# A change to a kernel

A Trainium2 kernel in Tile. Each change is traced through the code before it is run; then its result is given, and at the end why.

## The inputs

From the reference program:

~~~python
D_MODEL = 1024
BATCH = 1
SEQ = 256
DEPTH = 2
HEAD_DIM = 64
A_HEADS = 8
A_WIDTH = A_HEADS * HEAD_DIM
B_WIDTH = 512
C_GROUPS = 4
C_WIDTH = 512
D_HEADS = 8
D_WIDTH = D_HEADS * HEAD_DIM
MOBA_BLOCK = 256
MOBA_TOPK = 3
MOBA_Q_CHUNK = 128
CONV_K = 31
SGU_CHUNK = 128
SB_Q_BLOCK = 128
D_FF = 2816
ROPE_THETA = 10000.0
RMS_EPS = 1e-6
LN_EPS = 1e-5
N_EVEN = (DEPTH + 1) // 2
N_ODD = DEPTH // 2
AB_IN = 3 * A_WIDTH + 2 * B_WIDTH
CD_IN = 2 * C_WIDTH + 3 * D_WIDTH
kernel_name = "hybrid_moba_conv_gmlp_stickbreak_trunk"
_first_inputs = setup_inputs
_narrow_inputs = setup_inputs
_drawn_inputs = setup_inputs
def setup_inputs(seed: int = 0) -> dict:
    key = jax.random.key(seed)
    ks = jax.random.split(key, 17)
    f32 = jnp.float32
    nrm = lambda k, shape, s: jax.random.normal(k, shape, f32) * s
    return {
        'x': jax.random.normal(ks[0], (BATCH, SEQ, D_MODEL), f32),
        'norm_g': 1.0 + nrm(ks[1], (DEPTH, 6, D_MODEL), 0.02),
        'ffn_w_gate': nrm(ks[2], (DEPTH, 2, D_MODEL, D_FF), D_MODEL ** -0.5),
        'ffn_w_up': nrm(ks[3], (DEPTH, 2, D_MODEL, D_FF), D_MODEL ** -0.5),
        'ffn_w_down': nrm(ks[4], (DEPTH, 2, D_FF, D_MODEL), D_FF ** -0.5),
        'ab_w_in': nrm(ks[5], (N_EVEN, D_MODEL, AB_IN), D_MODEL ** -0.5),
        'ab_w_out': nrm(ks[6], (N_EVEN, A_WIDTH + B_WIDTH, D_MODEL), (A_WIDTH + B_WIDTH) ** -0.5),
        'conv_w': nrm(ks[7], (N_EVEN, CONV_K, B_WIDTH), CONV_K ** -0.5),
        'conv_b': nrm(ks[8], (N_EVEN, B_WIDTH), 0.02),
        'conv_ln_g': 1.0 + nrm(ks[9], (N_EVEN, B_WIDTH), 0.02),
        'conv_ln_b': nrm(ks[10], (N_EVEN, B_WIDTH), 0.02),
        'cd_w_in': nrm(ks[11], (N_ODD, D_MODEL, CD_IN), D_MODEL ** -0.5),
        'cd_w_out': nrm(ks[12], (N_ODD, C_WIDTH + D_WIDTH, D_MODEL), (C_WIDTH + D_WIDTH) ** -0.5),
        'sgu_ln_g': 1.0 + nrm(ks[13], (N_ODD, C_WIDTH), 0.02),
        'sgu_ln_b': nrm(ks[14], (N_ODD, C_WIDTH), 0.02),
        'sgu_w': nrm(ks[15], (N_ODD, C_GROUPS, SGU_CHUNK, SGU_CHUNK), SGU_CHUNK ** -0.5),
        'sgu_b': 1.0 + nrm(ks[16], (N_ODD, C_GROUPS, SGU_CHUNK), 0.02),
    }
def setup_inputs(seed=0):
    import zlib
    import numpy as np
    out = dict(_first_inputs(seed))
    spreads = {}
    factors = {}
    for name, (base, spread) in spreads.items():
        noise = np.random.default_rng([zlib.crc32(name.encode()), seed]).standard_normal(out[name].shape)
        drawn = base * np.exp(spread * noise) if base else spread * noise
        out[name] = __import__('jax').numpy.asarray(drawn.astype(out[name].dtype))
    for name, factor in factors.items():
        out[name] = (out[name] * factor).astype(out[name].dtype)
    return out
def setup_inputs(seed=0):
    out = dict(_narrow_inputs(seed))
    wider = {'conv_ln_g': 3.53, 'conv_ln_b': 3.83, 'sgu_ln_g': 12.0, 'sgu_ln_b': 12.0, 'sgu_b': 9.97}
    for name, times in wider.items():
        mean = out[name].mean()
        out[name] = (mean + times * (out[name] - mean)).astype(out[name].dtype)
    return out
def setup_inputs(seed=0):
    import zlib
    import numpy as np
    out = dict(_drawn_inputs(seed))
    spreads = {}
    factors = {}
    for name, (base, spread) in spreads.items():
        noise = np.random.default_rng([zlib.crc32(name.encode()), seed]).standard_normal(out[name].shape)
        drawn = base * np.exp(spread * noise) if base else spread * noise
        out[name] = __import__('jax').numpy.asarray(drawn.astype(out[name].dtype))
    for name, factor in factors.items():
        out[name] = (out[name] * factor).astype(out[name].dtype)
    return out
~~~

## The kernel

This version passes the check below.

~~~python
import math
from contextlib import ExitStack
import numpy as np
import concourse.bass as bass
import concourse.tile as tile
from concourse import mybir
from concourse._compat import with_exitstack
F32 = mybir.dt.float32
F32R = mybir.dt.float32r
BF16 = mybir.dt.bfloat16
AF = mybir.ActivationFunctionType
ALU = mybir.AluOpType
AX = mybir.AxisListType
P = 128
D = 1024
KD = D // P
FF = 2816
FC = 256
NFC = FF // FC
NH = 8
HD = 64
CW = 512
TAPS = 31
PAD = TAPS - 1
NEG = -1e30
PRE_SCALE = 1.0 / 32.0
NW = 9
NRAW = 5
LAG = 2.4
PAIRS = ((2, 3), (5, 6), (8, 9))
SIDE, EARLY = 13, 5
C_ID, C_ONES, C_MEAN, C_CAUSW, C_ROPE, C_MNEG, C_MSTRICT = 0, 128, 256, 384, 512, 768, 1024
C_KEEP, C_END = 768, 1280
def f32v(ap):
    return ap.bitcast(F32)
@with_exitstack
def trunk(ctx, tc, x, norm_g, w_gate, w_up, w_down, ab_in, ab_out, conv_w, conv_b, conv_g, conv_bb,
          cd_in, cd_out, sgu_g, sgu_b, sgu_w, sgu_bs, consts, out):
    nc = tc.nc
    cp = ctx.enter_context(tc.tile_pool(name="cp", bufs=1))
    wp = ctx.enter_context(tc.tile_pool(name="wp", bufs=1))
    sp = ctx.enter_context(tc.tile_pool(name="sp", bufs=1))
    pp = ctx.enter_context(tc.tile_pool(name="pp", bufs=1, space=bass.MemoryType.PSUM))
    def ps_acc(name, t):
        return pp.tile([P, 512], F32, tag=f"acc{t}", name=name, bufs=2)
    def ps_mm(name):
        return pp.tile([P, 512], F32, tag="mm", name=name, bufs=2)
    def ps_tr(name):
        return pp.tile([P, 512], F32, tag="tr", name=name, bufs=2)
    xs = [cp.tile([P, D], F32, name=f"x{t}") for t in range(2)]
    cst = cp.tile([P, C_KEEP], F32, name="cst")
    ident = cst[:, C_ID:C_ID + P]
    ones = cst[:, C_ONES:C_ONES + P]
    meanw = cst[:, C_MEAN:C_MEAN + P]
    causw = cst[:, C_CAUSW:C_CAUSW + P]
    mhalf = cp.tile([P, 1], F32, name="mhalf")
    nc.gpsimd.memset(mhalf, -0.5)
    early = cp.tile([P, 1], F32, name="early")
    nc.scalar.activation(early, mhalf, AF.Silu)
    def prep(loads, name):
        return split_raw(load(loads, name), name)
    def load(loads, name):
        raw = wp.tile([P, 2048], F32, tag="raw", name=f"raw_{name}", bufs=NRAW)
        for dst, src in loads(raw):
            nc.sync.dma_start(dst, src)
        return raw
    def split_raw(raw, name):
        units = []
        for u in range(2):
            hi = wp.tile([P, 1024], F32R, tag="hi", name=f"hi{u}_{name}", bufs=NW)
            lo = wp.tile([P, 1024], F32R, tag="lo", name=f"lo{u}_{name}", bufs=NW)
            r = raw[:, u * 1024:(u + 1) * 1024]
            nc.scalar.activation(hi, r, AF.Copy)
            nc.vector.tensor_tensor(lo, r, f32v(hi), op=ALU.subtract)
            units.append((hi, lo))
        return units
    def halves(t):
        return [(xs[t][:, o:o + 512], x[0, t * P:(t + 1) * P, o:o + 512]) for o in (0, 512)]
    def prep_gu(l, j, c):
        units = []
        for half in range(2):
            def loads(raw):
                v = raw.rearrange("p (k g f) -> p k g f", k=4, g=2)
                rows = slice(half * 512, half * 512 + 512)
                cols = slice(c * FC, (c + 1) * FC)
                if (l, j, c) == (0, 0, 0):
                    pairs = [(v[:, k:k + 2, g, :], w[l, j, half * 512 + k * P:half * 512 + (k + 2) * P, cols].rearrange("(k p) f -> p k f", p=P))
                             for k in (0, 2) for g, w in ((0, w_gate), (1, w_up))]
                    return pairs[:2] + halves(1) + pairs[2:] if half == 0 else pairs
                return [(v[:, :, g, :], w[l, j, rows, cols].rearrange("(k p) f -> p k f", p=P))
                        for g, w in ((0, w_gate), (1, w_up))]
            units += prep(loads, f"gu{l}{j}_{c}_{half}")
        return [(hi[:, o:o + 512], lo[:, o:o + 512]) for hi, lo in units for o in (0, 512)]
    def load_block(l, j, c, half):
        def loads(raw):
            v = raw.rearrange("p (k g f) -> p k g f", k=4, g=2)
            return [(v[:, :, g, :], w[l, j, half * 512:half * 512 + 512, c * FC:(c + 1) * FC].rearrange("(k p) f -> p k f", p=P))
                    for g, w in ((0, w_gate), (1, w_up))]
        return load(loads, f"b{l}{j}_{c}_{half}")
    def prep_in(w, c, name):
        units = []
        for half in range(2):
            def loads(raw):
                v = raw.rearrange("p (k f) -> p k f", k=4)
                return [(v, w[0, half * 512:half * 512 + 512, c * 512:(c + 1) * 512].rearrange("(k p) f -> p k f", p=P))]
            units += prep(loads, f"{name}_{c}_{half}")
        return [(hi[:, o:o + 512], lo[:, o:o + 512]) for hi, lo in units for o in (0, 512)]
    def prep_rows(w, r0, name):
        def loads(raw):
            v = raw.rearrange("p (k f) -> p k f", k=2)
            return [(v, w[r0:r0 + 256, :].rearrange("(k p) f -> p k f", p=P))]
        return prep(loads, name)
    def mm3(ps, xh, xl, wh, wl, first, last):
        nc.tensor.matmul(ps, xh, wh, start=first, stop=False)
        nc.tensor.matmul(ps, xh, wl, start=False, stop=False)
        nc.tensor.matmul(ps, xl, wh, start=False, stop=last)
    def transposes(src, name, n=4):
        ps = ps_tr(name)
        for i in range(n):
            nc.tensor.transpose(ps[:, i * P:(i + 1) * P], src[:, i * P:(i + 1) * P], ident)
        return ps
    def split(ps, hi, lo):
        nc.scalar.activation(hi, ps, AF.Copy)
        nc.vector.tensor_tensor(lo, ps, f32v(hi), op=ALU.subtract)
    def xT_tiles(t, name):
        hi = sp.tile([P, KD, P], F32R, tag=f"xh{t}", name=f"xh{t}_{name}")
        lo = sp.tile([P, KD, P], F32R, tag=f"xl{t}", name=f"xl{t}_{name}")
        return hi, lo
    def in_turn(dst, src):
        tc.keep_in_program_order(nc.sync.dma_start(dst, src))
    def row_of(row, n):
        return bass.AP(tensor=row.tensor, offset=row.offset, ap=[[0, P], [1, n]])
    def g_row(l, i):
        g = sp.tile([P, D], F32, tag="g", name=f"g{l}_{i}", bufs=1)
        in_turn(g, row_of(norm_g[l, i], D))
        return g
    def rstd_of(s, eps, name):
        v = sp.tile([P, 2], F32, tag="rv", name=f"v_{name}", bufs=4)
        nc.vector.tensor_scalar(v[:, 0:1], s[:, 0:1], s[:, 1:2], eps, op0=ALU.add, op1=ALU.add)
        nc.gpsimd.tensor_tensor(v[:, 1:2], v[:, 0:1], mhalf, op=ALU.pow)
        return v[:, 1:2]
    def ffn_norm(t, gi, name, r=None):
        hi, lo = xT_tiles(t, name)
        if r is None:
            s = sp.tile([P, 2], F32, tag="rs", name=f"s2_{name}{t}", bufs=4)
            for j in range(2):
                junk = sp.tile([P, 512], F32, tag="y", name=f"j2{j}_{name}{t}", bufs=2)
                nc.scalar.activation(junk, xs[t][:, j * 512:(j + 1) * 512], AF.Square, scale=PRE_SCALE, accum_out=s[:, j:j + 1])
            r = rstd_of(s, 1e-6, f"p{name}{t}")
        whole = []
        for j in range(2):
            y = sp.tile([P, 512], F32, tag="y", name=f"y{j}_{name}{t}", bufs=2)
            nc.scalar.activation(y, xs[t][:, j * 512:(j + 1) * 512], AF.Copy, scale=r)
            ps = transposes(y, f"xT{j}_{name}{t}")
            a = sp.tile([P, 512], F32, tag="tok", name=f"a{j}_{name}{t}", bufs=4)
            gk = gT[:, gi * KD + 4 * j:gi * KD + 4 * j + 4, None].to_broadcast([P, 4, P])
            nc.vector.tensor_tensor(a.rearrange("p (a b) -> p a b", b=P), ps.rearrange("p (a b) -> p a b", b=P), gk, op=ALU.mult)
            split(a, hi[:, 4 * j:4 * j + 4].rearrange("p a b -> p (a b)"), lo[:, 4 * j:4 * j + 4].rearrange("p a b -> p (a b)"))
            whole.append(a)
        return hi, lo, None, whole
    def pre_norm(t, gi, name):
        s = sp.tile([P, 2], F32, tag="rs", name=f"s2_{name}{t}", bufs=4)
        hi, lo = xT_tiles(t, name) if gi else [sp.tile([P, KD, P], F32R, tag=tag, name=f"{tag}_{name}{t}", bufs=1) for tag in (("S1", "S2"), ("S3", "tg"))[t]]
        for j in range(2):
            ps = transposes(xs[t][:, j * 512:(j + 1) * 512], f"xT{j}_{name}{t}")
            y = sp.tile([P, 512], F32, tag="y", name=f"y{j}_{name}{t}", bufs=2)
            gk = gT[:, gi * KD + 4 * j:gi * KD + 4 * j + 4, None].to_broadcast([P, 4, P])
            nc.vector.tensor_tensor(y.rearrange("p (a b) -> p a b", b=P), ps.rearrange("p (a b) -> p a b", b=P), gk, op=ALU.mult)
            split(y, hi[:, 4 * j:4 * j + 4].rearrange("p a b -> p (a b)"), lo[:, 4 * j:4 * j + 4].rearrange("p a b -> p (a b)"))
        for j in range(2):
            c = slice(j * 512, (j + 1) * 512)
            junk = sp.tile([P, 512], F32, tag="y", name=f"j2{j}_{name}{t}", bufs=2)
            nc.scalar.activation(junk, xs[t][:, c], AF.Square, scale=PRE_SCALE, accum_out=s[:, j:j + 1])
        return hi, lo, rstd_of(s, 1e-6, f"p{name}{t}"), None
    def post_norm(t, acc, g, half, name, last=False):
        sc = PRE_SCALE * (2.0 if half else 1.0)
        eps = 1e-6 * (4.0 if half else 1.0)
        s = sp.tile([P, 2], F32, tag="rs", name=f"s1_{name}{t}", bufs=4)
        tg = sp.tile([P, D], F32, tag="tg", name=f"tg_{name}{t}", bufs=1)
        for j in range(2):
            junk = sp.tile([P, 512], F32, tag="y", name=f"j1{j}_{name}{t}", bufs=2)
            nc.scalar.activation(junk, acc[j], AF.Square, scale=sc, accum_out=s[:, j:j + 1])
        r = rstd_of(s, eps, f"q{name}{t}")
        for j in range(2):
            nc.vector.tensor_tensor(tg[:, j * 512:(j + 1) * 512], acc[j], g[:, j * 512:(j + 1) * 512], op=ALU.mult)
        n = 4 if last else 2
        for j in range(n):
            c = slice(j * D // n, (j + 1) * D // n)
            nc.vector.scalar_tensor_tensor(xs[t][:, c], tg[:, c], r, xs[t][:, c], op0=ALU.mult, op1=ALU.add)
            if last:
                nc.sync.dma_start(out[0, t * P:(t + 1) * P, c], xs[t][:, c])
    def rows_product(t, acc, hi, lo, kts, units, first, last):
        for j in range(2):
            for i, kt in enumerate(kts):
                wh, wl = units[i]
                mm3(acc[j], hi[:, kt, :], lo[:, kt, :], wh[:, j * 512:(j + 1) * 512], wl[:, j * 512:(j + 1) * 512],
                    first and i == 0, last and i == len(kts) - 1)
    def ffn(l, j, pre, tail, hooks=()):
        gu_u, dn_u, hT, acc = {}, {}, {}, {}
        def both(_, c):
            gu_u[c] = prep_gu(l, j, c)
            if 1 not in pre:
                pre[1] = pre_norm(1, 0, "l0f0")
            ps = [ps_mm(f"gu{l}{j}_{t}_{c}") for t in range(2)]
            for u in range(0, KD, 2):
                for t in range(2):
                    for k in (u, u + 1):
                        mm3(ps[t], pre[t][0][:, k, :], pre[t][1][:, k, :], *gu_u[c][k], k == 0, k == KD - 1)
            for t in range(2):
                gated(t, c, ps[t])
            if (l, j, c) == (0, 0, 0):
                for t in range(2):
                    pre[t] = ffn_norm(t, 0, "l0n", pre[t][2])
        def GU(t, c):
            if c not in gu_u:
                gu_u[c] = prep_gu(l, j, c)
            hi, lo = pre[t][0:2]
            ps = ps_mm(f"gu{l}{j}_{t}_{c}")
            for k in range(KD):
                wh, wl = gu_u[c][k]
                mm3(ps, hi[:, k, :], lo[:, k, :], wh, wl, k == 0, k == KD - 1)
            gated(t, c, ps)
        def gated(t, c, ps):
            r = pre[t][2]
            sg = sp.tile([P, FC], F32, tag="p", name=f"sg{l}{j}_{t}_{c}", bufs=2)
            nc.scalar.activation(sg, ps[:, 0:FC], AF.Silu, scale=1.0 if r is None else r)
            h = sp.tile([P, FC], F32, tag="pts", name=f"h{l}{j}_{t}_{c}", bufs=2)
            if r is None:
                nc.vector.tensor_tensor(h, ps[:, FC:2 * FC], sg, op=ALU.mult)
            else:
                nc.vector.scalar_tensor_tensor(h, ps[:, FC:2 * FC], r, sg, op0=ALU.mult, op1=ALU.mult)
            hT[t, c] = h
        def T(t, c):
            h = hT[t, c]
            ps = transposes(h, f"hT{l}{j}_{t}_{c}", 2)
            d = sp.tile([P, 4, P], F32R, tag=("qT", "kT")[t], name=f"hs{l}{j}_{t}_{c}", bufs=2)
            hi, lo = d[:, 0:2, :], d[:, 2:4, :]
            split(ps[:, 0:FC], hi.rearrange("p a b -> p (a b)"), lo.rearrange("p a b -> p (a b)"))
            hT[t, c] = (hi, lo)
        def Dn(t, c):
            if c not in dn_u:
                dn_u[c] = prep_rows(w_down[l, j], c * FC, f"dn{l}{j}_{c}")
            if c == 0:
                acc[t] = [ps_acc(f"f{l}{j}_{t}_{i}", t) for i in range(2)]
            hi, lo = hT[t, c]
            rows_product(t, acc[t], hi, lo, (0, 1), dn_u[c], c == 0, c == NFC - 1)
            if c == NFC - 1:
                tail(t, acc[t])
        first = (l, j) == (0, 0)
        pairs = PAIRS
        S = {}
        def sums():
            (a11, a12), (a21, a22) = pre[0][3], pre[1][3]
            for n, dst, x, y, op in ((1, a22, a21, a22, ALU.add), (3, a21, a11, a21, ALU.subtract),
                                     (2, a11, a22, a11, ALU.subtract), (4, a12, a12, a11, ALU.subtract)):
                nc.vector.tensor_tensor(dst, x, y, op=op)
                d = sp.tile([P, 8, P], F32R, tag=f"S{n}" if n < 4 else "tg", name=f"S{n}_{l}{j}", bufs=1)
                split(dst, d[:, 0:4].rearrange("p a b -> p (a b)"), d[:, 4:8].rearrange("p a b -> p (a b)"))
                S[n] = (d[:, 0:4], d[:, 4:8])
        def block(t, half):
            return [pre[t][i][:, 4 * half:4 * half + 4] for i in range(2)]
        W = {}
        def product(ps, A, units, first, last):
            for k in range(4):
                wh, wl = units[k // 2]
                o = slice(k % 2 * 512, k % 2 * 512 + 512)
                tc_skip = dict(skip_group_check=True)
                nc.tensor.matmul(ps, A[0][:, k, :], wh[:, o], start=first and k == 0, stop=False, **tc_skip)
                nc.tensor.matmul(ps, A[0][:, k, :], wl[:, o], start=False, stop=False, **tc_skip)
                nc.tensor.matmul(ps, A[1][:, k, :], wh[:, o], start=False, stop=k == 3, **tc_skip)
        def M(i, a):
            b = a + 1
            n = f"{l}{j}_{a}"
            if i == 0:
                if not S:
                    sums()
                w = W[a] = {}
                w["m"] = sp.tile([P, 2, 512], F32, tag="cacc", name=f"m{n}")
                w["u"] = sp.tile([P, 2, 512], F32, tag="hpad", name=f"u{n}")
                w["b11"] = load_block(l, j, a, 0)
                units = split_raw(w["b11"], f"b11_{n}")
                w["b22"] = load_block(l, j, b, 1)
                w["b12"] = load_block(l, j, b, 0)
                w["X"] = ps_mm(f"gX{n}")
                product(w["X"], block(0, 0), units, True, False)
                nc.scalar.activation(w["m"][:, 0], w["X"], AF.Copy)
                return
            w = W[a]
            m1, m5, u1, u2 = w["m"][:, 0], w["m"][:, 1], w["u"][:, 0], w["u"][:, 1]
            if i == 1:
                nc.vector.tensor_tensor(w["b12"], w["b22"], w["b12"], op=ALU.subtract)
                nc.vector.tensor_tensor(w["b11"], w["b12"], w["b11"], op=ALU.add)
                units = split_raw(w["b11"], f"t2_{n}")
                w["b21"] = load_block(l, j, a, 1)
                w["Y"] = ps_mm(f"gY{n}")
                product(w["Y"], S[2], units, True, False)
                nc.vector.tensor_tensor(u1, w["Y"], m1, op=ALU.add)
            elif i == 2:
                units = split_raw(w["b21"], f"b21_{n}")
                product(w["X"], block(0, 1), units, False, True)
                gated(0, a, w["X"])
            elif i == 3:
                units = split_raw(w["b12"], f"t3_{n}")
                product(w["Y"], S[3], units, False, False)
                nc.vector.tensor_tensor(u2, w["Y"], m1, op=ALU.add)
            elif i == 4:
                nc.vector.tensor_tensor(w["b12"], w["b22"], w["b11"], op=ALU.subtract)
                units = split_raw(w["b12"], f"t1_{n}")
                w["X2"] = ps_mm(f"gX2{n}")
                product(w["X2"], S[1], units, True, False)
                nc.scalar.activation(m5, w["X2"], AF.Copy)
                nc.vector.tensor_tensor(u2, u2, m5, op=ALU.add)
                gated(1, b, u2)
            elif i == 5:
                nc.vector.tensor_tensor(w["b21"], w["b21"], w["b11"], op=ALU.subtract)
                units = split_raw(w["b21"], f"t4_{n}")
                product(w["Y"], block(1, 1), units, False, True)
                c = sp.tile([P, 512], F32, tag="va", name=f"c21_{n}", bufs=2)
                nc.vector.tensor_tensor(c, w["Y"], m1, op=ALU.add)
                gated(1, a, c)
            else:
                units = split_raw(w["b22"], f"b22_{n}")
                product(w["X2"], S[4], units, False, True)
                c = sp.tile([P, 512], F32, tag="va", name=f"c12_{n}", bufs=2)
                nc.vector.tensor_tensor(c, w["X2"], u1, op=ALU.add)
                gated(0, b, c)
        inside = {c for pair in pairs for c in pair}
        e = NFC - 1
        G = [(both, 0, 0), (both, 0, 1)] if first else [(GU, 0, 0), (GU, 0, 1), (T, 0, 0), (Dn, 0, 0), (GU, 1, 0), (GU, 1, 1)]
        for c in range(2, e):
            if c not in inside:
                G.append((both, 0, c))
            elif (c, c + 1) in pairs:
                G.extend((M, i, c) for i in range(7))
        G.append((GU, 0, e))
        makes = {2: (0, 0), 4: (1, 1), 5: (1, 0), 6: (0, 1)}
        price = {M: 1.0, GU: 2.0, both: 4.0, T: 0.1, Dn: 1.0}
        total = sum(price[f] for f, _, _ in G if f not in (T, Dn)) + 2
        seq, made, turned_, clock, gone, downs = [], [], [], 0.0, 0.0, 0
        def emit(f, t, c, cost):
            nonlocal clock
            seq.append((f, t, c))
            clock += cost
        hold = False
        def settle():
            nonlocal downs
            while True:
                if made and clock - made[0][0] >= 0.9:
                    _, t, c = made.pop(0)
                    emit(T, t, c, 0.1)
                    turned_.append((clock, t, c))
                elif [x for x in turned_ if not (hold and x[1])] and clock - turned_[0][0] >= 0.4 and downs < gone * 2 * NFC / total - LAG:
                    x = [x for x in turned_ if not (hold and x[1])][0]
                    turned_.remove(x)
                    _, t, c = x
                    emit(Dn, t, c, 1.0)
                    downs += 1
                else:
                    return
        for f, t, c in G:
            if f in (T, Dn):
                emit(f, t, c, price[f])
                made[:] = [m for m in made if m[1:] != (t, c)]
                downs += f is Dn
                continue
            emit(f, t, c, price[f])
            gone += price[f]
            hold = hold or (f, t, c) == (M, 6, pairs[-1][0])
            if f is both:
                made += [(clock, 0, c), (clock, 1, c)]
            elif f is GU:
                made.append((clock, t, c))
            elif t in makes:
                made.append((clock, makes[t][0], c + makes[t][1]))
            if (f, t, c) not in ((GU, 0, e), (GU, 0, 0)) and (first or (f, t, c) != (GU, 0, 1)):
                settle()
        late = [(T, t, c) for _, t, c in made if (t, c) != (0, e)]
        rest = [(t, c) for _, t, c in turned_] + [(t, c) for _, t, c in made if (t, c) != (0, e)]
        zero, one = [(Dn, t, c) for t, c in rest if t == 0], [(Dn, t, c) for t, c in rest if t == 1]
        seq += late + zero + [(T, 0, e)] + one[:-2] + [(Dn, 0, e), (GU, 1, e)] + one[-2:-1] + [(T, 1, e)] + one[-1:] + [(Dn, 1, e)]
        hooks = dict(hooks)
        for i, (f, t, c) in enumerate(seq):
            if i in hooks:
                hooks[i]()
            f(t, c)
    def in_proj(t, c, units, pre, name):
        hi, lo = pre[t][0:2]
        ps = ps_mm(f"{name}_{t}_{c}")
        for k in range(KD):
            mm3(ps, hi[:, k, :], lo[:, k, :], units[k][0], units[k][1], k == 0, k == KD - 1)
        return ps
    def tok(name, bufs=4):
        return sp.tile([P, 512], F32, tag="tok", name=name, bufs=bufs)
    turns = [(0, 0), (0, 1), (1, 0), (1, 1)] + [(t, ci) for ci in (2, 3, 4) for t in range(2)]
    def even_mixer(pre, tail):
        nm = "ab"
        units, oT = {}, {}
        order = [4, 3, 0, 1, 2]
        sg, qT, kT, va = {}, {}, {}, {}
        hpad = sp.tile([P, 4, PAD + 256], F32, tag="hpad", name="hpad")
        nc.gpsimd.memset(hpad[:, :, 256:256 + PAD], 0.0)
        cacc = sp.tile([P, 4, 256], F32, tag="cacc", name="cacc")
        cs = {}
        def rope_tables(t):
            cs[t] = sp.tile([P, P], F32, tag="cs", name=f"cs{t}", bufs=2)
            nc.vector.tensor_scalar(cs[t], cst[:, C_ROPE + t * P:C_ROPE + (t + 1) * P], pre[t][2], None, op0=ALU.mult)
        def rope(t, ps, name):
            v = ps.rearrange("p (h d) -> p h d", d=HD)
            t1 = tok(f"t1_{name}{t}")
            t2 = tok(f"t2_{name}{t}")
            t1v = t1.rearrange("p (h d) -> p h d", d=HD)
            t2v = t2.rearrange("p (h d) -> p h d", d=HD)
            c = cs[t][:, None, 0:HD].to_broadcast([P, NH, HD])
            s0 = cs[t][:, None, HD:HD + 32].to_broadcast([P, NH, 32])
            s1 = cs[t][:, None, HD + 32:2 * HD].to_broadcast([P, NH, 32])
            nc.vector.tensor_tensor(t1v, v, c, op=ALU.mult)
            nc.vector.tensor_tensor(t2v[:, :, 0:32], v[:, :, 32:64], s0, op=ALU.mult)
            nc.vector.tensor_tensor(t2v[:, :, 32:64], v[:, :, 0:32], s1, op=ALU.mult)
            nc.vector.tensor_tensor(t1, t1, t2, op=ALU.add)
            pt = transposes(t1, f"rT_{name}{t}")
            d = sp.tile([P, 4, P], F32, tag=name, name=f"{name}{t}", bufs=2)
            nc.scalar.activation(d.rearrange("p a b -> p (a b)"), pt, AF.Copy, scale=0.125 if name == "qT" else 1.0)
            return d
        def attention(t):
            oh, ol = xT_tiles(t, "oT")
            oT[t] = (oh, ol)
            nk = t + 1
            hb = 4 // nk
            w = nk * P
            po = ps_acc(f"po{t}", 0)
            nc.tensor.matmul(po, idb, zb, start=True, stop=False, skip_group_check=True)
            for b in range(NH // hb):
                s = ps_mm(f"s{t}_{b}")
                sv = s.rearrange("p (h k) -> p h k", k=w)
                mk = mneg[:, P - t * P:2 * P].rearrange("p (o k) -> p o k", o=1).to_broadcast([P, hb, w])
                nc.tensor.matmul(sv, idb, mk, start=True, stop=False, skip_group_check=True)
                heads = [2 * (b * hb % 4 + i) + b * hb // 4 for i in range(hb)]
                for i, h in enumerate(heads):
                    r = slice((h % 2) * HD, (h % 2) * HD + HD)
                    for a in range(nk):
                        nc.tensor.matmul(sv[:, i, a * P:(a + 1) * P], qT[t][r, h // 2, :], kT[a][r, h // 2, :],
                                         start=False, stop=True, skip_group_check=True)
                mx = sp.tile([P, 12], F32, tag="mx", name=f"mx{t}_{b}", bufs=3)
                nc.vector.tensor_reduce(mx[:, 0:hb], sv, axis=AX.X, op=ALU.max, negate=True)
                p = sp.tile([P, 512], F32, tag="p", name=f"p{t}_{b}", bufs=2)
                pv = p.rearrange("p (h k) -> p h k", k=w)
                for i in range(hb):
                    nc.scalar.activation(pv[:, i, :], sv[:, i, :], AF.Exp, bias=mx[:, i:i + 1], accum_out=mx[:, 4 + i:5 + i])
                nc.vector.reciprocal(mx[:, 8:8 + hb], mx[:, 4:4 + hb])
                nc.vector.tensor_tensor(pv, pv, mx[:, 8:8 + hb, None].to_broadcast([P, hb, w]), op=ALU.mult)
                pt = transposes(p, f"pT{t}_{b}")
                pts = sp.tile([P, 512], F32, tag="pts", name=f"pts{t}_{b}", bufs=2)
                nc.scalar.activation(pts, pt, AF.Copy)
                for i, h in enumerate(heads):
                    for a in range(nk):
                        nc.tensor.matmul(po[(h % 2) * HD:(h % 2) * HD + HD, (h // 2) * P:(h // 2 + 1) * P], va[a][:, h * HD:(h + 1) * HD],
                                         pts[:, (i * nk + a) * P:(i * nk + a + 1) * P], start=False, stop=(a == nk - 1), skip_group_check=True)
            split(po, oh[:, 0:4].rearrange("p a b -> p (a b)"), ol[:, 0:4].rearrange("p a b -> p (a b)"))
        side = sp.tile([P, 4, 256], F32, tag="tg", name="cside", bufs=1)
        def side_taps(taps, lo, hi):
            for j in taps:
                for i in range(2):
                    c = slice(2 * i, 2 * i + 2)
                    total = side[:, c, lo:hi]
                    y = total if j == 0 else sp.tile([P, 2, 256], F32, tag="y", name=f"cy{j}_{i}_{lo}", bufs=2)[:, :, 0:hi - lo]
                    nc.gpsimd.tensor_tensor(y, hpad[:, c, PAD - j + lo:PAD - j + hi], cwT[:, c, j:j + 1].to_broadcast([P, 2, hi - lo]), op=ALU.mult)
                    if j > 0:
                        nc.gpsimd.tensor_tensor(total, total, y, op=ALU.add)
        def conv():
            side_taps(range(EARLY), 0, P)
            side_taps(range(EARLY, SIDE), 0, 2 * P)
            pc = [ps_acc(f"conv{i}", 1) for i in range(2)]
            for j in range(SIDE, TAPS):
                for i in range(4):
                    src = hpad[:, i, PAD - j:PAD - j + 256]
                    acc = pc[i // 2][:, (i % 2) * 256:(i % 2) * 256 + 256]
                    if j == SIDE:
                        nc.vector.tensor_scalar(acc, src, cwT[:, i, j:j + 1], cvec[:, i:i + 1], op0=ALU.mult, op1=ALU.add)
                    else:
                        nc.vector.scalar_tensor_tensor(acc, src, cwT[:, i, j:j + 1], acc, op0=ALU.mult, op1=ALU.add)
            for i in range(2):
                c = slice(2 * i, 2 * i + 2)
                nc.vector.tensor_tensor(cacc[:, c, :], pc[i].rearrange("p (a b) -> p a b", a=2), side[:, c, :], op=ALU.add)
        def conv_norm():
            pm = ps_tr("cmean")
            for i in range(4):
                nc.tensor.matmul(pm[:, 0:256], meanw, cacc[:, i, :], start=(i == 0), stop=(i == 3))
            nc.vector.tensor_tensor(cacc, cacc, pm[:, None, 0:256].to_broadcast([P, 4, 256]), op=ALU.subtract)
            sq = sp.tile([P, 4, 256], F32, tag="tg", name="csq", bufs=1)
            nc.scalar.activation(sq, cacc, AF.Square)
            pvr = ps_tr("cvar")
            for t in range(2):
                for i in range(4):
                    nc.tensor.matmul(pvr[:, 64 * t:64 * t + 1], sq[:, i, (1 - t) * P:(2 - t) * P], meanw[:, 0:1], start=(i == 0), stop=(i == 3))
            pb = ps_tr("crstd")
            for t in range(2):
                v = sp.tile([P, 2], F32, tag="rv", name=f"cv{t}", bufs=4)
                nc.vector.tensor_scalar(v[:, 0:1], pvr[:, 64 * t:64 * t + 1], 1e-5, None, op0=ALU.add)
                nc.gpsimd.tensor_tensor(v[:, 1:2], v[:, 0:1], mhalf, op=ALU.pow)
                dg = sp.tile([P, P], F32, tag="dg", name=f"dg{t}", bufs=2)
                nc.vector.tensor_scalar(dg, ident, v[:, 1:2], None, op0=ALU.mult)
                nc.tensor.matmul(pb[:, (1 - t) * P:(2 - t) * P], ones, dg, start=True, stop=True)
            nc.vector.tensor_tensor(cacc, cacc, pb[:, None, 0:256].to_broadcast([P, 4, 256]), op=ALU.mult)
            for i in range(4):
                nc.scalar.activation(cacc[:, i, :], cacc[:, i, :], AF.Silu, bias=cvec[:, 8 + i:9 + i], scale=cvec[:, 4 + i:5 + i])
            for t in range(2):
                oh, ol = oT[t]
                src = cacc[:, :, (1 - t) * P:(2 - t) * P]
                nc.scalar.activation(oh[:, 4:8, :], src, AF.Copy)
                nc.vector.tensor_tensor(ol[:, 4:8, :], src, f32v(oh[:, 4:8, :]), op=ALU.subtract)
        def evac(t, ci, ps):
            if ci == 0:
                sg[t] = tok(f"sg{t}")
                nc.scalar.activation(sg[t], ps, AF.Sigmoid, scale=pre[t][2])
            elif ci == 1:
                h = tok(f"hc{t}")
                nc.vector.scalar_tensor_tensor(h, ps, pre[t][2], sg[t], op0=ALU.mult, op1=ALU.mult)
                pt = transposes(h, f"hcT{t}")
                nc.scalar.activation(hpad[:, :, (1 - t) * P:(2 - t) * P], pt.rearrange("p (a b) -> p a b", b=P), AF.Copy)
            elif ci == 2:
                rope_tables(t)
                qT[t] = rope(t, ps, "qT")
            elif ci == 3:
                kT[t] = rope(t, ps, "kT")
            else:
                va[t] = sp.tile([P, 512], F32, tag="va", name=f"va{t}", bufs=2)
                nc.scalar.activation(va[t], ps, AF.Copy, scale=pre[t][2])
        ow = []
        def proj(t, ci):
            if ci not in units:
                units[ci] = prep_in(ab_in, order[ci], nm)
            evac(t, ci, in_proj(t, ci, units[ci], pre, nm))
        def out_proj(t):
            if not ow:
                ow.extend(prep_rows(ab_out[0], 256 * i, f"abo{i}") for i in range(4))
            acc = [ps_acc(f"m0_{t}_{i}", t) for i in range(2)]
            for i in range(4):
                rows_product(t, acc, oT[t][0], oT[t][1], (2 * i, 2 * i + 1), ow[i], i == 0, i == 3)
            tail(t, acc)
        for t, ci in turns:
            proj(t, ci)
            if (t, ci) == (1, 0):
                side_taps(range(EARLY), P, 2 * P)
            if ci == 4:
                attention(t)
        conv()
        conv_norm()
        for t in range(2):
            out_proj(t)
    def odd_mixer(pre, tail):
        nm = "cd"
        units, oT = {}, {}
        order = [2, 3, 4, 1, 0]
        qT, kT, vs = {}, {}, {}
        gb = sp.tile([P, 2, 512], F32, tag="hpad", name="sgu_gb")
        lng, lnb = gb[:, 0, :], gb[:, 1, :]
        for dst, src in ((lng, sgu_g), (lnb, sgu_b)):
            row = src[0]
            in_turn(dst, row_of(row, 512))
        both = sp.tile([P, 2, 512], F32, tag="cacc", name="vl")
        vl = [both[:, t, :] for t in range(2)]
        def oT_of(t):
            if t not in oT:
                oT[t] = xT_tiles(t, "oT2")
            return oT[t]
        def headsT(t, ps, sc, name):
            s = tok(f"tk_{name}{t}")
            nc.scalar.activation(s, ps, AF.Copy, scale=sc)
            pt = transposes(s, f"sT_{name}{t}")
            d = sp.tile([P, 4, P], F32, tag=name, name=f"s{name}{t}", bufs=2)
            nc.vector.tensor_copy(d.rearrange("p a b -> p (a b)"), pt)
            return d
        def stick(t):
            oh, ol = oT_of(t)
            po = ps_acc(f"so{t}", 0)
            nc.tensor.matmul(po, idb, zb, start=True, stop=False, skip_group_check=True)
            nk = t + 1
            w = nk * P
            hb = 4 // nk
            for b in range(NH // hb):
                heads = [2 * (b * hb % 4 + i) + b * hb // 4 for i in range(hb)]
                z = ps_mm(f"z{t}_{b}")
                zv = z.rearrange("p (h k) -> p h k", k=w)
                nc.tensor.matmul(zv, idb, mstrict[:, None, 0:w].to_broadcast([P, hb, w]), start=True, stop=False, skip_group_check=True)
                for i, h in enumerate(heads):
                    r = slice((h % 2) * HD, (h % 2) * HD + HD)
                    for a in range(nk):
                        nc.tensor.matmul(zv[:, i, a * P:(a + 1) * P], qT[t][r, h // 2, :], kT[t - a][r, h // 2, :],
                                         start=False, stop=True, skip_group_check=True)
                G = sp.tile([P, 512], F32, tag="p", name=f"G{t}_{b}", bufs=2)
                nc.scalar.activation(G, z, AF.Sigmoid, scale=-1.0)
                A = tok(f"A{t}_{b}")
                nc.scalar.activation(A, z, AF.Sigmoid)
                C = sp.tile([P, 512], F32, tag="pts", name=f"C{t}_{b}", bufs=2)
                for i in range(hb):
                    c = slice(i * w, (i + 1) * w)
                    nc.vector.tensor_tensor_scan(C[:, c], G[:, c], ones[:, 0:1].to_broadcast([P, w]), 1.0, ALU.mult, ALU.mult)
                Av = A.rearrange("p (h k) -> p h k", k=w)
                Cv = C.rearrange("p (h k) -> p h k", k=w)
                nc.vector.tensor_tensor(Av[:, :, 1:w], Av[:, :, 1:w], Cv[:, :, 0:w - 1], op=ALU.mult)
                pt = transposes(A, f"aT{t}_{b}")
                AT = tok(f"AT{t}_{b}")
                nc.scalar.activation(AT, pt, AF.Copy)
                for i, h in enumerate(heads):
                    for a in range(nk):
                        nc.tensor.matmul(po[(h % 2) * HD:(h % 2) * HD + HD, (h // 2) * P:(h // 2 + 1) * P], vs[t - a][:, h * HD:(h + 1) * HD],
                                         AT[:, (i * nk + a) * P:(i * nk + a + 1) * P], start=False, stop=(a == nk - 1), skip_group_check=True)
            split(po, oh[:, 4:8].rearrange("p a b -> p (a b)"), ol[:, 4:8].rearrange("p a b -> p (a b)"))
        def evac(t, ci, ps):
            r = pre[t][2]
            if ci == 0:
                r8 = sp.tile([P, 1], F32, tag="r8", name=f"r8_{t}", bufs=2)
                nc.vector.tensor_scalar(r8, r, 0.125, None, op0=ALU.mult)
                qT[t] = headsT(t, ps, r8, "qT")
            elif ci == 1:
                kT[t] = headsT(t, ps, r, "kT")
            elif ci == 2:
                vs[t] = sp.tile([P, 512], F32, tag="va", name=f"sv{t}", bufs=2)
                nc.scalar.activation(vs[t], ps, AF.Copy, scale=r)
            elif ci == 3:
                v = tok(f"gv{t}")
                nc.scalar.activation(v, ps, AF.Gelu_apprx_tanh, scale=r)
                st = sp.tile([P, 8], F32, tag="bn", name=f"bn{t}", bufs=2)
                nc.vector.bn_stats(st[:, 0:6], v)
                mv = sp.tile([P, 4], F32, tag="mv", name=f"mv{t}", bufs=2)
                nc.vector.bn_aggr(mv[:, 0:2], st[:, 0:6])
                nc.vector.tensor_scalar(mv[:, 2:3], mv[:, 1:2], 1e-5, None, op0=ALU.add)
                nc.gpsimd.tensor_tensor(mv[:, 3:4], mv[:, 2:3], mhalf, op=ALU.pow)
                nc.vector.tensor_scalar(v, v, mv[:, 0:1], mv[:, 3:4], op0=ALU.subtract, op1=ALU.mult)
                nc.vector.tensor_tensor(v, v, lng, op=ALU.mult)
                nc.vector.tensor_tensor(vl[t], v, lnb, op=ALU.add)
            else:
                u = tok(f"gu{t}")
                nc.scalar.activation(u, ps, AF.Gelu_apprx_tanh, scale=r)
                pm = ps_acc(f"mix{t}", 0)
                for g in range(4):
                    nc.tensor.matmul(pm[:, g * P:(g + 1) * P], swT[:, g, :], vl[t][:, g * P:(g + 1) * P], start=True, stop=True)
                for g in range(4):
                    c = slice(g * P, (g + 1) * P)
                    nc.vector.scalar_tensor_tensor(u[:, c], pm[:, c], sbT[:, g:g + 1], u[:, c], op0=ALU.add, op1=ALU.mult)
                oh, ol = oT_of(t)
                pt = transposes(u, f"ocT{t}")
                split(pt, oh[:, 0:4].rearrange("p a b -> p (a b)"), ol[:, 0:4].rearrange("p a b -> p (a b)"))
        ow = []
        def proj(t, ci):
            if ci not in units:
                units[ci] = prep_in(cd_in, order[ci], nm)
            evac(t, ci, in_proj(t, ci, units[ci], pre, nm))
        def out_proj(t):
            if not ow:
                ow.extend(prep_rows(cd_out[0], 256 * i, f"cdo{i}") for i in range(4))
            acc = [ps_acc(f"m1_{t}_{i}", t) for i in range(2)]
            for i in range(4):
                rows_product(t, acc, oT[t][0], oT[t][1], (2 * i, 2 * i + 1), ow[i], i == 0, i == 3)
            tail(t, acc)
        for t, ci in turns:
            proj(t, ci)
        for t in range(2):
            stick(t)
        for t in range(2):
            out_proj(t)
    zb = cp.tile([P, 512], BF16, name="zb")
    nc.vector.memset(zb, 0.0)
    warm = ps_tr("warm")
    for i in range(8):
        nc.tensor.matmul(warm, zb[:, 0:P], zb, start=True, stop=True)
    nc.scalar.dma_start(cst[:, 0:P], consts[:, 0:P])
    gT = cp.tile([P, 6 * KD], F32, name="gT")
    gt_sb = sp.tile([6 * KD, P], F32, tag="gt", name="gt_sb", bufs=1)
    def g_rows(n):
        return gt_sb[n * KD:(n + 1) * KD], norm_g[n // 3, 2 * (n % 3)].rearrange("(k p) -> k p", p=P)
    def g_columns(n0, n1):
        pt = ps_tr(f"gT{n0}")
        nc.tensor.transpose(pt[:, 0:KD * n1], gt_sb[0:KD * n1], ident[0:KD * n1, 0:KD * n1])
        nc.vector.tensor_copy(gT[:, KD * n0:KD * n1], pt[:, KD * n0:KD * n1])
    nc.scalar.dma_start(*g_rows(0))
    for dst, src in halves(0):
        nc.sync.dma_start(dst, src)
    g_columns(0, 1)
    pre = {0: pre_norm(0, 0, "l0f0")}
    idb = cp.tile([P, P], BF16, name="idb")
    nc.vector.tensor_copy(idb, ident)
    mneg = cp.tile([P, 2 * P], BF16, name="mneg")
    mstrict = cp.tile([P, 2 * P], BF16, name="mstrict")
    cwT = cp.tile([P, 4, TAPS], F32, name="cwT")
    cvec = cp.tile([P, 12], F32, name="cvec")
    swT = cp.tile([P, 4, P], F32, name="swT")
    sbT = cp.tile([P, 4], F32, name="sbT")
    small = {}
    def small_loads():
        for n in range(1, 6):
            in_turn(*g_rows(n))
        in_turn(cst[:, P:C_KEEP], consts[:, P:C_KEEP])
        masks = sp.tile([P, 512], F32, tag="tok", name="masks", bufs=4)
        in_turn(masks[:, 0:C_END - C_KEEP], consts[:, C_KEEP:C_END])
        nc.gpsimd.tensor_copy(mneg, masks[:, 0:2 * P])
        nc.gpsimd.tensor_copy(mstrict, masks[:, 2 * P:4 * P])
        small["cw"] = sp.tile([P, 512], F32, tag="tok", name="cw_sb", bufs=4)
        in_turn(small["cw"][0:TAPS, :], conv_w[0])
        small["cv"] = sp.tile([12, P], F32, tag="dg", name="cv_sb", bufs=2)
        for i, vv in enumerate((conv_b, conv_g, conv_bb)):
            in_turn(small["cv"][4 * i:4 * i + 4], vv[0].rearrange("(a b) -> a b", b=P))
        small["sw"] = sp.tile([P, 4, P], F32, tag="tok", name="sw_sb", bufs=4)
        in_turn(small["sw"], sgu_w[0].rearrange("g t s -> t g s"))
        small["sb"] = sp.tile([4, P], F32, tag="dg", name="sbt_sb", bufs=2)
        in_turn(small["sb"], sgu_bs[0])
    def small_weights():
        cw_sb, cv_sb, sw_sb, sbt_sb = (small[k] for k in ("cw", "cv", "sw", "sb"))
        pt = ps_tr("cwT_ps")
        for i in range(4):
            nc.tensor.transpose(pt[:, i * 32:i * 32 + TAPS], cw_sb[0:TAPS, i * P:(i + 1) * P], ident[0:TAPS, 0:TAPS])
        nc.tensor.transpose(pt[:, P:P + 12], cv_sb, ident[0:12, 0:12])
        nc.vector.tensor_copy(cwT, pt[:, 0:P].rearrange("p (i j) -> p i j", j=32)[:, :, 0:TAPS])
        nc.vector.tensor_copy(cvec, pt[:, P:P + 12])
        pt = ps_tr("swT_ps")
        for g in range(4):
            nc.tensor.transpose(pt[:, g * P:(g + 1) * P], sw_sb[:, g, :], ident)
        nc.vector.tensor_tensor(swT, pt.rearrange("p (g t) -> p g t", t=P), causw[:, None, :].to_broadcast([P, 4, P]), op=ALU.mult)
        pt = ps_tr("sbT_ps")
        nc.tensor.transpose(pt[:, 0:4], sbt_sb, ident[0:4, 0:4])
        nc.vector.tensor_copy(sbT, pt[:, 0:4])
    state = {"pre": pre}
    def tail_of(l, i_post, half, nxt, name):
        gp = {}
        def tail(t, acc):
            if not gp:
                gp["post"] = g_row(l, i_post)
            post_norm(t, acc, gp["post"], half, name, last=nxt is None)
            if nxt is not None:
                norm = pre_norm if nxt[1] == 2 else ffn_norm
                state.setdefault("next", {})[t] = norm(t, 3 * nxt[0] + nxt[1] // 2, name)
        return tail
    def step(run, *args):
        run(*args)
        state["pre"] = state.pop("next", None)
    for l in range(2):
        step(ffn, l, 0, state["pre"], tail_of(l, 1, True, (l, 2), f"l{l}m"), ((14, small_loads), (28, lambda: g_columns(1, 6))) if l == 0 else ())
        if l == 0:
            small_weights()
        step(even_mixer if l == 0 else odd_mixer, state["pre"], tail_of(l, 3, False, (l, 4), f"l{l}f1"))
        step(ffn, l, 1, state["pre"], tail_of(l, 5, True, (1, 0) if l == 0 else None, f"l{l + 1}f0"))
def constants():
    c = np.zeros((P, C_END), np.float32)
    i = np.arange(P)
    c[:, C_ID:C_ID + P] = np.eye(P)
    c[:, C_ONES:C_ONES + P] = 1.0
    c[:, C_MEAN:C_MEAN + P] = 1.0 / CW
    c[:, C_CAUSW:C_CAUSW + P] = i[:, None] >= i[None, :]
    c[:, C_MNEG + P:C_MNEG + 2 * P] = np.where(i[None, :] >= i[:, None], 0.0, NEG)
    c[:, C_MSTRICT:C_MSTRICT + P] = np.where(i[None, :] > i[:, None], 0.0, NEG)
    inv = np.float32(10000.0) ** (-np.arange(0, HD, 2, dtype=np.float32) / np.float32(HD))
    for t in range(2):
        ang = (t * P + P - 1 - i).astype(np.float32)[:, None] * inv[None, :].astype(np.float32)
        cos, sin = np.cos(ang), np.sin(ang)
        c[:, C_ROPE + t * P:C_ROPE + (t + 1) * P] = np.concatenate([cos, cos, -sin, sin], axis=1)
    return c
_INS = ['x', 'norm_g', 'ffn_w_gate', 'ffn_w_up', 'ffn_w_down', 'ab_w_in', 'ab_w_out', 'conv_w', 'conv_b', 'conv_ln_g', 'conv_ln_b',
        'cd_w_in', 'cd_w_out', 'sgu_ln_g', 'sgu_ln_b', 'sgu_w', 'sgu_b']
TURNED = {'x': (1,), 'sgu_w': (2, 3), 'sgu_b': (2,)}
def turned(a, axes):
    for ax in axes:
        s = a.shape
        a = np.flip(a.reshape(s[:ax] + (s[ax] // P, P) + s[ax + 1:]), ax + 1).reshape(s)
    return a
def kernel(**inputs):
    import concourse.bacc as _bacc
    from concourse.bass_utils import run_bass_kernel_spmd as _run
    nc = _bacc.Bacc("TRN2", target_bir_lowering=False, num_devices=1)
    arrays, args = {}, []
    for name in _INS + ['consts']:
        a = constants() if name == 'consts' else np.asarray(inputs[name])
        if name in TURNED:
            a = turned(a, TURNED[name])
        a = np.ascontiguousarray(a)
        arrays[f"in_{name}_dram"] = a
        args.append(nc.dram_tensor(f"in_{name}_dram", a.shape, mybir.dt.from_np(a.dtype), kind="ExternalInput").ap())
    args.append(nc.dram_tensor("out_0_dram", (1, 256, D), F32, kind="ExternalOutput").ap())
    with tile.TileContext(nc) as tc:
        trunk(tc, *args)
    r = _run(nc, [arrays], core_ids=[0])
    return np.ascontiguousarray(turned(r.results[0]["out_0_dram"], (1,)))
~~~

## The check

Each version is built for the chip and then run in the instruction-level simulator with its race detector on. The run must end, and the outputs must be finite and agree with the reference within bounds. A version can fail by a data race, a semaphore race, a deadlock, NaN or inf, wrong values, a read of memory that it has not written, or a refusal by the build. The simulator fills memory that was never written with NaN and refuses most reads of bytes that still belong to an earlier tile. Tile gives a tile its slot at its first write; tiles of one tag take their slots in the order in which the code first writes them, while other ready work may be reordered; a deadlock over slots is found when the kernel is built.

## Change 1, to the kernel above

~~~diff
--- before.py
+++ after.py
@@ -55,6 +55,7 @@
     causw = cst[:, C_CAUSW:C_CAUSW + P]
     mhalf = cp.tile([P, 1], F32, name="mhalf")
     nc.gpsimd.memset(mhalf, -0.5)
+    nc.gpsimd.memset(ones, 1.0)
     early = cp.tile([P, 1], F32, name="early")
     nc.scalar.activation(early, mhalf, AF.Silu)
     def prep(loads, name):
@@ -139,31 +140,18 @@
         nc.vector.tensor_scalar(v[:, 0:1], s[:, 0:1], s[:, 1:2], eps, op0=ALU.add, op1=ALU.add)
         nc.gpsimd.tensor_tensor(v[:, 1:2], v[:, 0:1], mhalf, op=ALU.pow)
         return v[:, 1:2]
-    def ffn_norm(t, gi, name, r=None):
-        hi, lo = xT_tiles(t, name)
-        if r is None:
-            s = sp.tile([P, 2], F32, tag="rs", name=f"s2_{name}{t}", bufs=4)
-            for j in range(2):
-                junk = sp.tile([P, 512], F32, tag="y", name=f"j2{j}_{name}{t}", bufs=2)
-                nc.scalar.activation(junk, xs[t][:, j * 512:(j + 1) * 512], AF.Square, scale=PRE_SCALE, accum_out=s[:, j:j + 1])
-            r = rstd_of(s, 1e-6, f"p{name}{t}")
+    def pre_norm(t, gi, name):
+        ffn = gi % 3 != 1
+        s = sp.tile([P, 2], F32, tag="rs", name=f"s2_{name}{t}", bufs=4)
+        hi, lo = xT_tiles(t, name) if not ffn else [sp.tile([P, KD, P], F32R, tag=tag, name=f"{tag}_{name}{t}", bufs=1) for tag in (("S1", "S2"), ("S3", "tg"))[t]]
         whole = []
         for j in range(2):
-            y = sp.tile([P, 512], F32, tag="y", name=f"y{j}_{name}{t}", bufs=2)
-            nc.scalar.activation(y, xs[t][:, j * 512:(j + 1) * 512], AF.Copy, scale=r)
-            ps = transposes(y, f"xT{j}_{name}{t}")
-            a = sp.tile([P, 512], F32, tag="tok", name=f"a{j}_{name}{t}", bufs=4)
-            gk = gT[:, gi * KD + 4 * j:gi * KD + 4 * j + 4, None].to_broadcast([P, 4, P])
-            nc.vector.tensor_tensor(a.rearrange("p (a b) -> p a b", b=P), ps.rearrange("p (a b) -> p a b", b=P), gk, op=ALU.mult)
-            split(a, hi[:, 4 * j:4 * j + 4].rearrange("p a b -> p (a b)"), lo[:, 4 * j:4 * j + 4].rearrange("p a b -> p (a b)"))
-            whole.append(a)
-        return hi, lo, None, whole
-    def pre_norm(t, gi, name):
-        s = sp.tile([P, 2], F32, tag="rs", name=f"s2_{name}{t}", bufs=4)
-        hi, lo = xT_tiles(t, name) if gi else [sp.tile([P, KD, P], F32R, tag=tag, name=f"{tag}_{name}{t}", bufs=1) for tag in (("S1", "S2"), ("S3", "tg"))[t]]
-        for j in range(2):
             ps = transposes(xs[t][:, j * 512:(j + 1) * 512], f"xT{j}_{name}{t}")
-            y = sp.tile([P, 512], F32, tag="y", name=f"y{j}_{name}{t}", bufs=2)
+            if ffn:
+                y = sp.tile([P, 512], F32, tag="tok", name=f"a{j}_{name}{t}", bufs=4)
+                whole.append(y)
+            else:
+                y = sp.tile([P, 512], F32, tag="y", name=f"y{j}_{name}{t}", bufs=2)
             gk = gT[:, gi * KD + 4 * j:gi * KD + 4 * j + 4, None].to_broadcast([P, 4, P])
             nc.vector.tensor_tensor(y.rearrange("p (a b) -> p a b", b=P), ps.rearrange("p (a b) -> p a b", b=P), gk, op=ALU.mult)
             split(y, hi[:, 4 * j:4 * j + 4].rearrange("p a b -> p (a b)"), lo[:, 4 * j:4 * j + 4].rearrange("p a b -> p (a b)"))
@@ -171,7 +159,18 @@
             c = slice(j * 512, (j + 1) * 512)
             junk = sp.tile([P, 512], F32, tag="y", name=f"j2{j}_{name}{t}", bufs=2)
             nc.scalar.activation(junk, xs[t][:, c], AF.Square, scale=PRE_SCALE, accum_out=s[:, j:j + 1])
-        return hi, lo, rstd_of(s, 1e-6, f"p{name}{t}"), None
+        return hi, lo, rstd_of(s, 1e-6, f"p{name}{t}"), whole
+    def normed(t, pre, name):
+        hi, lo = xT_tiles(t, name)
+        dg = sp.tile([P, P], F32, tag="dg", name=f"dg_{name}{t}", bufs=2)
+        nc.vector.tensor_scalar(dg, ident, pre[2], None, op0=ALU.mult)
+        ps = ps_tr(f"r_{name}{t}")
+        nc.tensor.matmul(ps[:, 0:P], ones, dg, start=True, stop=True)
+        for j, a in enumerate(pre[3]):
+            v = a.rearrange("p (a b) -> p a b", b=P)
+            nc.vector.tensor_tensor(v, v, ps[:, None, 0:P].to_broadcast([P, 4, P]), op=ALU.mult)
+            split(a, hi[:, 4 * j:4 * j + 4].rearrange("p a b -> p (a b)"), lo[:, 4 * j:4 * j + 4].rearrange("p a b -> p (a b)"))
+        return hi, lo, None, pre[3]
     def post_norm(t, acc, g, half, name, last=False):
         sc = PRE_SCALE * (2.0 if half else 1.0)
         eps = 1e-6 * (4.0 if half else 1.0)
@@ -208,9 +207,11 @@
                         mm3(ps[t], pre[t][0][:, k, :], pre[t][1][:, k, :], *gu_u[c][k], k == 0, k == KD - 1)
             for t in range(2):
                 gated(t, c, ps[t])
-            if (l, j, c) == (0, 0, 0):
-                for t in range(2):
-                    pre[t] = ffn_norm(t, 0, "l0n", pre[t][2])
+            if first and c == 1:
+                renorm()
+        def renorm():
+            for t in range(2):
+                pre[t] = normed(t, pre[t], f"n{l}{j}")
         def GU(t, c):
             if c not in gu_u:
                 gu_u[c] = prep_gu(l, j, c)
@@ -220,6 +221,8 @@
                 wh, wl = gu_u[c][k]
                 mm3(ps, hi[:, k, :], lo[:, k, :], wh, wl, k == 0, k == KD - 1)
             gated(t, c, ps)
+            if (t, c) == (1, 1):
+                renorm()
         def gated(t, c, ps):
             r = pre[t][2]
             sg = sp.tile([P, FC], F32, tag="p", name=f"sg{l}{j}_{t}_{c}", bufs=2)
@@ -690,7 +693,7 @@
     def small_loads():
         for n in range(1, 6):
             in_turn(*g_rows(n))
-        in_turn(cst[:, P:C_KEEP], consts[:, P:C_KEEP])
+        in_turn(cst[:, C_MEAN:C_KEEP], consts[:, C_MEAN:C_KEEP])
         masks = sp.tile([P, 512], F32, tag="tok", name="masks", bufs=4)
         in_turn(masks[:, 0:C_END - C_KEEP], consts[:, C_KEEP:C_END])
         nc.gpsimd.tensor_copy(mneg, masks[:, 0:2 * P])
@@ -727,8 +730,7 @@
                 gp["post"] = g_row(l, i_post)
             post_norm(t, acc, gp["post"], half, name, last=nxt is None)
             if nxt is not None:
-                norm = pre_norm if nxt[1] == 2 else ffn_norm
-                state.setdefault("next", {})[t] = norm(t, 3 * nxt[0] + nxt[1] // 2, name)
+                state.setdefault("next", {})[t] = pre_norm(t, 3 * nxt[0] + nxt[1] // 2, name)
         return tail
     def step(run, *args):
         run(*args)
~~~

### Trace

1. Hunks in order.
 - (a) A gpsimd memset writes `ones`, which is `cst[:, 128:256]`.
 - (b) `ffn_norm` goes. `pre_norm` gains `ffn = gi % 3 != 1`, chooses tags S1/S2 and S3/tg for any ffn input, and keeps its products in tag `tok`.
 - (c) `pre_norm` returns `whole`. New `normed` uses tags xh/xl, `dg`, one `tr` bank, a matmul and two in-place multiplies.
 - (d) `both` renorms at c == 1 of the first ffn instead of c == 0.
 - (e) `GU` renorms after (1,1).
 - (f) The small constants load starts at column 256 instead of 128.
 - (g) `tail` always calls `pre_norm`.

2. Who writes `ones` before its first read? The first reader is now `normed`, in `both(0,1)` at seq index 1, ahead of `small_loads` at index 14. `nc.gpsimd.memset(ones, 1.0)` is issued at the top, and Tile orders the matmul behind it. The DMA into `cst[:, 0:P]` covers columns 0..127, the late DMA 256..767, and the memset 128..255. Together they cover the 768 columns with no overlap. `conv_norm` and `tensor_tensor_scan` read the same 1.0 as before.

3. The flag values. `tail` passes `3 * nxt[0] + nxt[1] // 2`: (0,2) gives 1, (0,4) gives 2, (1,0) gives 3, (1,2) gives 4, (1,4) gives 5, and the start gives 0. Modulo 3, only 1 and 4 yield 1, and those are the mixers. They keep xh/xl and tag `y`, and read only `pre[t][0:2]` and `pre[t][2]`, so an empty `whole` is harmless.

4. Is r applied exactly once? Before renorm, hi/lo hold x·g transposed. `gated` reads `r = pre[t][2]`, applies `scale=r` in Silu and multiplies the up half by r. Later ffns start G with GU(0,0), GU(0,1), T(0,0), Dn(0,0), GU(1,0), GU(1,1); all four GUs see the raw pair with r. `if (t, c) == (1, 1)` comes after `gated`, so r is still there for that call. Then r is None and hi/lo are scaled. In the first ffn, `both` c = 0 and 1 use r, and renorm follows both `gated` calls of c = 1. G there has no GU(1,1), so there is no second renorm. `both` at c = 4 and 7 fails `c == 1`. The closing GU(0,10) and GU(1,10) take the scaled tiles with None.

5. Values in `normed`. `dg` is ident times r per partition, so dg[k,n] = r[k] when k = n. `matmul(ps, ones, dg)` gives sum over k of 1·dg[k,n] = r[n] on every partition. `a` is laid out feature partition, then (4 chunks, 128 tokens), and the broadcast [P,4,P] multiplies along the tokens. That is the wanted axis. Operands are plain F32, and each sum has one nonzero term. The output spans 128 columns of one bank with start and stop both set. The multiply has one PSUM input and one SBUF input, which the Trainium skill's PSUM page allows (at most one tensor from PSUM on VectorE). `ps` is written in 0:P and read in 0:P. Elementwise in place, with identical patterns, raises no overlap trouble.

6. The `whole` tiles against `sums`. `sums` runs at M(0,2), after renorm in either order, so a11..a22 are multiplied by r by then, and the S splits agree with `block` from xh/xl. The earlier raw `split` reads of `a` precede the in-place write; Tile tracks that write-after-read.

7. Do four `tok` slots suffice? Two go to t = 0 and two to t = 1, held until `sums`.
 - First ffn: seq starts both(0,0), both(0,1), then T(0,0), T(1,0), perhaps a Dn or two, then M(0,2). The clock after the second both is 8, and total is near 40, so few Dns fit. `sums` therefore precedes index 14, where `masks` wants a `tok`. No cycle.
 - Its tail has gi = 1 and takes no `tok`, so cw and sw can keep theirs until `small_weights`.
 - Later tails: `out_proj` and the Dn tail use no `tok` between t = 0 and t = 1, and the next ffn takes none before `sums`.

8. Tag `tg`, one slot, looks like the tight spot. Could post_norm(1) need it while lo of t = 1 holds it? The order is tg_0, tg_1, then lo_1 from `pre_norm(1)`. tg_0 ends with post_norm(0); tg_1 ends with the `scalar_tensor_tensor` calls that also produce the xs that `pre_norm(1)` transposes. lo_1 is last read in GU(1,1), or both(0,1), and S4 is written at M(0,2). `side` and `csq` lie before `out_proj`, and the next tg_0 follows M(6,8), the last reader of S4. Each holder's last reader is earlier in program order than the next first write.

9. S1, S2 and S3 across ffns. tail(0) runs inside Dn(0,10), after all M steps, so the old sums are finished. The remaining GU(1,10), T and Dn read xh1, xl1 and hT, not the old sums. The new raw hi/lo end at the fourth GU. `sums` then writes S1, S3, S2 and tg, after renorm. The tiles are [P,8,P] F32R both ways, 4096 bytes.

10. xh/xl have one buffer. After a mixer they hold oT, whose readers in `rows_product` precede the next ffn's `normed`. From ffn(0,1) to ffn(1,0), xh1 is last read by the old GU(1,10), long before `normed(1)`. The next mixer's `pre_norm(0)` takes xh0 after GU(0,10) and all blocks.

11. `dg`, two slots. cv_sb and sbt_sb hold both from index 14 until `small_weights`. The first ffn's two `normed` tiles are used at index 1 and freed by their matmuls; no other `normed` falls in that window. Even-mixer dg tiles come after the small ones are read. `dg` was already [P,P] F32, so it does not grow.

12. `rv`, four slots. The tails make q0, p0, q1, p1 in turn; p0 and p1 last to `normed`. No further `rv` is made before the next tail or mixer, so even four distinct slots suffice. In the first ffn only p0 and p1 exist. `rs` is short-lived.

13. PSUM. `normed` takes a `tr` bank, and its reader is VectorE, two multiplies. Dn(0,0) may hold acc0 open across it, in other banks. Eight banks in all, unchanged. Nothing in `normed` depends on a later T, so the `tr` rotation moves.

14. Names. `n{l}{j}` is distinct for each ffn; no leftover call to `ffn_norm` is printed. `pre[1]` is made in `both(0,0)` before renorm reads it. g_columns(1,6) at index 28 precedes every tail, so gT columns for gi 1..5 are written.

15. Weighing. Scaling after the product instead of before changes only rounding; hi/lo pairs carry it. The riskiest new access is the S3/tg pair held from `tail(1)` to GU(1,1), closed by `renorm()` standing ahead of M(0,2), where `sums` first writes S4. No fault was found in values, slots or operand rules. The forecast is a pass.

Verdict before the run: it passes the check (chance of passing: 90 in 100).

### Result

The version passed the check. It also gave the right result on a Trainium2 chip.

## Why change 1 passed

A near version read memory that it had not written, or went out of bounds:

~~~text
RuntimeError: Attempt to read data for sbuf tensor cst_69 (id: 8) accessed memory that's uninitialized
~~~

From that version to this one:

~~~diff
--- before.py
+++ after.py
@@ -56,4 +56,5 @@
     mhalf = cp.tile([P, 1], F32, name="mhalf")
     nc.gpsimd.memset(mhalf, -0.5)
+    nc.gpsimd.memset(ones, 1.0)
     early = cp.tile([P, 1], F32, name="early")
     nc.scalar.activation(early, mhalf, AF.Silu)
@@ -693,5 +694,5 @@
         for n in range(1, 6):
             in_turn(*g_rows(n))
-        in_turn(cst[:, P:C_KEEP], consts[:, P:C_KEEP])
+        in_turn(cst[:, C_MEAN:C_KEEP], consts[:, C_MEAN:C_KEEP])
         masks = sp.tile([P, 512], F32, tag="tok", name="masks", bufs=4)
         in_turn(masks[:, 0:C_END - C_KEEP], consts[:, C_KEEP:C_END])
~~~

The easiest place to break is the new early read of `ones`, in `nc.tensor.matmul(ps[:, 0:P], ones, dg, start=True, stop=True)`. In the first ffn, `renorm()` runs at the end of `both(0, 1)`, index 1 of `seq`. `small_loads` is hooked at index 14, and only `cst[:, 0:P]` is loaded before it.

The near version had no memset and loaded `cst[:, P:C_KEEP]` in `small_loads`, so columns 128 to 255 had no writer before that matmul. Its message names `cst_69` and uninitialized memory. It does not name the instruction; this matmul is the likely reader.

The line that prevents this is `nc.gpsimd.memset(ones, 1.0)`. The late load now starts at `C_MEAN` (256), so columns 0 to 127, 128 to 255 and 256 to 767 each have one writer. The deciding rule, that memory must be written before it is read, comes from the check's text and the message.

The rest holds in the code. `r` stays in `gated` until `renorm()`. `sums` comes only after that, so it sees scaled `whole` tiles and writes S4 into `tg` after the raw `lo` of t = 1 has had its last read.

The trace in hindsight. The forecast was right. Step 2 decided it: the memset comes first, the first read is at index 1, the late load at index 14. Recounted: `total` is 41, the first M step sits at index 4 with no Dn before it, the three column ranges make 768, and PSUM uses eight banks. Step 7's "perhaps a Dn or two" was left open; the code gives none there. The pass, in the simulator and on the chip, settles the doubts over the `tok`, `tg` and `dg` slots and over the rounding from scaling after the product. No step rested on left-out lines.

To carry over. When a change adds an earlier reader of part of a constant tile that is filled in pieces, check which write covers exactly those columns and whether it is issued before the new read, rather than in a later hooked load.
